# A change to a kernel

A Trainium2 kernel in Tile. Each change is traced through the code before it is run; then its result is given, and at the end why.

## The inputs

From the reference program:

~~~python
D_MODEL = 1024
BATCH = 1
SEQ = 2048
DEPTH = 1
N_Q_HEADS = 16
N_KV_HEADS = 2
HEAD_DIM = 64
Q_GROUP = N_Q_HEADS // N_KV_HEADS
ATTN_WIDTH = N_Q_HEADS * HEAD_DIM
KV_WIDTH = N_KV_HEADS * HEAD_DIM
WINDOW = 128
BLOCK = 128
NEG_INF = -1e30
NUM_BUCKETS = 32
MAX_DISTANCE = 128
POOL_WINDOWS = (2, 4, 8, 16)
N_POOL_GROUPS = 4
POOL_WIDTH = D_MODEL
POOL_GROUP_WIDTH = POOL_WIDTH // N_POOL_GROUPS
DEEPNORM_ALPHA = (2 * DEPTH) ** 0.25
DEEPNORM_BETA = (8 * DEPTH) ** -0.25
LN_EPS = 1e-5
SPLITS = (ATTN_WIDTH, KV_WIDTH, KV_WIDTH, ATTN_WIDTH, POOL_WIDTH, POOL_WIDTH, D_MODEL, D_MODEL)
IN_WIDTH = sum(SPLITS)
kernel_name = "hybrid_swa_sink_pool_deepnorm_adaln"
_drawn_inputs = setup_inputs
def setup_inputs(seed: int = 0) -> dict:
    key = jax.random.key(seed)
    ks = jax.random.split(key, 16)
    f32 = jnp.float32
    n = lambda k, shape: jax.random.normal(k, shape, f32)
    return {
        "x": n(ks[0], (BATCH, SEQ, D_MODEL)),
        "c": n(ks[1], (BATCH, D_MODEL)),
        "rel_bias": 0.5 * n(ks[2], (NUM_BUCKETS, N_Q_HEADS)),
        "w_ada": 0.1 * D_MODEL ** -0.5 * n(ks[3], (DEPTH, D_MODEL, 3 * D_MODEL)),
        "b_ada": 0.01 * n(ks[4], (DEPTH, 3 * D_MODEL)),
        "w_in": D_MODEL ** -0.5 * n(ks[5], (DEPTH, D_MODEL, IN_WIDTH)),
        "sinks": n(ks[6], (DEPTH, N_Q_HEADS)),
        "w_pool_mix": POOL_GROUP_WIDTH ** -0.5 * n(ks[7], (DEPTH, N_POOL_GROUPS, POOL_GROUP_WIDTH, POOL_GROUP_WIDTH)),
        "pool_scale": 1.0 + 0.1 * n(ks[8], (DEPTH, POOL_WIDTH)),
        "w_attn_proj": DEEPNORM_BETA * ATTN_WIDTH ** -0.5 * n(ks[9], (DEPTH, ATTN_WIDTH, D_MODEL)),
        "w_pool_proj": DEEPNORM_BETA * POOL_WIDTH ** -0.5 * n(ks[10], (DEPTH, POOL_WIDTH, D_MODEL)),
        "w_out": DEEPNORM_BETA * D_MODEL ** -0.5 * n(ks[11], (DEPTH, D_MODEL, D_MODEL)),
        "ln_gain": 1.0 + 0.02 * n(ks[12], (DEPTH, D_MODEL)),
        "ln_bias": 0.02 * n(ks[13], (DEPTH, D_MODEL)),
    }
def setup_inputs(seed=0):
    import zlib
    import numpy as np
    out = dict(_drawn_inputs(seed))
    spreads = {}
    factors = {'c': 4.439,
     'rel_bias': 8.0,
     'w_ada': 4.447,
     'b_ada': 8.0,
     'sinks': 8.0,
     'pool_scale': 7.063,
     'w_attn_proj': 3.191,
     'ln_gain': 2.89,
     'ln_bias': 2.747}
    for name, (base, spread) in spreads.items():
        noise = np.random.default_rng([zlib.crc32(name.encode()), seed]).standard_normal(out[name].shape)
        drawn = base * np.exp(spread * noise) if base else spread * noise
        out[name] = __import__('jax').numpy.asarray(drawn.astype(out[name].dtype))
    for name, factor in factors.items():
        out[name] = (out[name] * factor).astype(out[name].dtype)
    return out
~~~

## The kernel

This version passes the check below. Parts that the changes do not touch are left out, as marked.

~~~python
import math
from contextlib import ExitStack
import numpy as np
import concourse.bass as bass
import concourse.tile as tile
from concourse import mybir
from concourse.masks import make_identity
from concourse._compat import with_exitstack
F32 = mybir.dt.float32
F32R = mybir.dt.float32r
AF = mybir.ActivationFunctionType
ALU = mybir.AluOpType
PSUM = bass.MemoryType.PSUM
DRAM = bass.MemoryType.DRAM
P = 128
D = 1024
S = 2048
KT = D // P
CH = 512
NCH = S // CH
NB = CH // P
HEADS = 16
HD = 64
# ... lines 24 to 47 left out
def kernel_body(
# ... lines 49 to 55 left out
    wadat: bass.AP,
    wada: bass.AP,
# ... lines 58 to 61 left out
    mix: bass.AP,
    pscale: bass.AP,
    wap: bass.AP,
    wpp: bass.AP,
    wout: bass.AP,
    gain: bass.AP,
    lnb: bass.AP,
    out: bass.AP,
):
    nc = tc.nc
    pe, act, dve, pool, sp = (Ordered(tc, e) for e in (nc.tensor, nc.scalar, nc.vector, nc.gpsimd, nc.sync))
    dp = ctx.enter_context(tc.tile_pool(name="dp", bufs=1, space=DRAM))
    cp = ctx.enter_context(tc.tile_pool(name="cp", bufs=1))
    ps = ctx.enter_context(tc.tile_pool(name="ps", bufs=1, space=PSUM))
# ... lines 76 to 82 stand in the diff
    psc = cp.tile([P, KT], F32, name="psc")
    carry = cp.tile([P, KT, 16], F32, name="carry")
    fix = cp.tile([P, 4, 16], F32, name="fix")
    mhalf = cp.tile([P, 1], F32, name="mhalf")
    warm = cp.tile([P, 1], F32, name="warm")
    wmix_d = dp.tile([KT, P, 2, KT, P], F32, name="wmix_d")
    e_d = dp.tile([HEADS, ET], F32, name="e_d")
    e_rep = dp.tile([P, HEADS, ET], F32, name="e_rep")
    gate_d = dp.tile([KT, P], F32, name="gate_d")
    set_names = ("B11", "T1", "T2", "B21", "T3", "B22", "T4", "B12")
    def set_store(name):
        return {n: dp.tile([2, P, 2, CH], F32, name=f"{name}_{n}") for n in set_names}
    def split_store(name):
        return {n: dp.tile([4, P, 2, CH], F32, name=f"{name}_{n}_split") for n in set_names}
    b12_d = dp.tile([2, P, 2, CH], F32, name="b12_d")
# ... lines 98 to 102 left out
    gates_d = {n: dp.tile([2, KT, 2, P, CH], F32, name=f"{n}_d") for n in ("ag", "pg", "ma", "mp")}
    y_d = dp.tile([S // P, P, KT, P], F32, name="y_d")
    def as32(ap):
        return ap.bitcast(F32)
    def low(engine, dst, src, hi):
        engine.tensor_tensor(dst, src, as32(hi), ALU.subtract)
    def mm(*args, **kw):
        pe.matmul(*args, **kw)
    def mm3(acc, whi, wlo, uhi, ulo, start, stop, **kw):
        mm(acc, whi, uhi, start=start, stop=False, **kw)
        mm(acc, whi, ulo, start=False, stop=False, **kw)
        mm(acc, wlo, uhi, start=False, stop=stop, **kw)
    def bank(tag="mm"):
        return ps.tile([P, CH], F32, tag=tag, bufs={"mm": 4, "lg": 2, "pt": 1, "pv": 1}[tag], name=tag)
    class Pools:
        def __init__(self, name, **bufs):
            self.name, self.bufs = name, bufs
        def __enter__(self):
            self.stack = ExitStack()
            self.t = self.stack.enter_context(tc.tile_pool(name=self.name, bufs=1, reuse_waits="tile"))
# ... lines 123 to 125 left out
        def weights(self):
            return wp.tile([P, 3, CH], F32, tag="W", bufs=2, name="W")
        def last(self, own):
            return (self.t if own else wp).tile([P, CH], F32, tag="A22", bufs=2, name="A22")
        def split(self):
            return wp.tile([P, D], F32R, tag="wset", bufs=4, name="w_set")
        def spare(self, dt=F32):
            return self.t.tile([P, D], dt, tag="spare", bufs=self.bufs["spare"], name="spare")
        def c(self, name="c", dt=F32, tag="c"):
            return self.t.tile([P, CH], dt, tag=tag, bufs=self.bufs[tag], name=name)
        def p(self, name):
            return self.c(name, tag="p")
    def split_set(name, i, src, n=1, eng=None):
        a, d = eng or (nc.scalar, nc.vector)
        t = sets[name]
        dst = t[:, i : i + n]
        hi, lo = dst[:, :, 0, :], dst[:, :, 1, :]
# ... lines 143 to 146 left out
    def build(ph, name, half, src):
        r = ph.spare()
        nc.sync.dma_start(r, src[half].rearrange("p a b -> p (a b)"))
        split_set(name, 2 * half, r.rearrange("p (a b) -> p a b", a=2), 2)
    def fill_set(name, half, src, eng=None):
        dst = as32(sets[name][:, 2 * half : 2 * half + 2])
        (eng or nc.sync).dma_start(dst, src[2 * half : 2 * half + 2].rearrange("i p h c -> p i h c"))
    def put(store, name, i, src):
        sp.dma_start(store[name][i // 2, :, i % 2, :], src)
    def kept_parts(ph, dst, src):
# ... lines 157 to 161 left out
        def keep():
            for h in range(2):
                sp.dma_start(dst[:, h, :], as32(t[h]))
        return split, keep
    def sums_to(ph, store, i, load, work, b12):
# ... lines 167 to 169 left out
        def fetch():
            b.extend((ph.spare(), ph.spare()))
            for r in range(2):
                load(b[r], r)
        def sub(out, a, c):
            return lambda: pool.tensor_tensor(x(*out), x(*a), x(*c), ALU.subtract)
        todo = [(0, fetch), (3, lambda: work(b[0], 0)), (3.5, lambda: work(b[1], 1))]
        todo += [(at, sub(*z)) for at, z in (
# ... lines 178 to 182 left out
        for at, name, z in (
            (4, "B11", (0, 0)), (4.7, "B12", (0, 1)), (5.4, "B21", (1, 0)), (6.1, "B22", (1, 1)),
            (8.5, "T1", (0, 1)), (10, "T2", (1, 1)), (11.5, "T4", (1, 0)), (13, "T3", (0, 0)),
        ):
            if b12 or name != "B12":
                split, keep = kept_parts(ph, store[name][i], lambda z=z: x(*z))
                todo += [(at, split), (at + 1, keep)]
        return sorted(todo, key=lambda t: t[0])
    def resplit(ph, name, half):
        r = []
        def fetch():
            r.append(ph.spare())
            sp.dma_start(r[0], ain_d[0][name][half].rearrange("p a b -> p (a b)"))
        todo = [(0, fetch)]
        for j in range(2):
            split, keep = kept_parts(ph, ain0_d[name][2 * half + j], lambda j=j: r[0][:, j * CH : (j + 1) * CH])
            todo += [(3 + j, split), (4 + j, keep)]
        return todo
    class Quad:
        def __init__(self, srcs, consume):
            self.srcs, self.consume = srcs, consume
        def load(self, ph, own, q=nc.sync, e=nc.gpsimd):
            self.w, self.a22 = ph.weights(), ph.last(own)
            x = self.w
# ... lines 207 to 221 stand in the diff
            return self.w[:, 0:2]
        def third(self):
            return self.w[:, 0:3:2]
    def halves(hi, lo):
        return [(hi[:, x * CH : (x + 1) * CH], lo[:, x * CH : (x + 1) * CH]) for x in range(2)]
    def by_two(t):
        return t.rearrange("p (a c) -> p a c", a=2)
    def pair_split(ph, raw, a=nc.scalar, d=nc.vector):
        hi, lo = ph.split(), ph.split()
        a.copy(by_two(hi), raw)
        low(d, by_two(lo), raw, by_two(hi))
        return halves(hi, lo)
    def half_split(ph, raw):
        s = ph.split()
# ... lines 236 to 239 left out
    def product(acc, w, name, first=False, i0=0, i1=4):
        t = sets[name]
        hi, lo = w
        for i in range(i0, i1):
            cols = slice(i * P, (i + 1) * P)
            mm3(
                acc,
                hi[:, cols],
                lo[:, cols],
                t[:, i, 0, :],
                t[:, i, 1, :],
                first and i == 0,
# ... lines 252 to 254 left out
    def front(ph, q, tick):
        w = pair_split(ph, q.first())
        q.mid()
        a, b = bank(), bank()
        product(a, w[0], "B11", True)
        tick()
        product(b, w[1], "T1", True)
        tick()
        return a, b, None, None
    def back(ph, grp, opened, nxt, own, tick):
        st = []
        for q, (a, b, c, w) in zip(grp, opened):
# ... lines 267 to 269 left out
            if w is None:
                w = pair_split(ph, q.second())
                q.late()
            if c is None:
                c = bank("lg")
                product(c, w[1], "T2", True)
            tick()
            nc.vector.tensor_tensor(u2, c, u2, ALU.add)
            nc.gpsimd.tensor_tensor(p5, p5, u2, ALU.add)
            product(a, w[0], "B21")
            tick()
            q.consume(ph, 0, 0, a)
            st.append((q, b, c, u2, p5))
        for x, (q, b, c, u2, p5) in enumerate(st):
            w = pair_split(ph, q.third())
            if x < len(nxt):
                nxt[x].load(ph, own)
            product(c, w[1], "T3", True)
            tick()
            nc.vector.tensor_tensor(p5, c, p5, ALU.add)
            q.consume(ph, 1, 1, p5)
            product(b, w[0], "B22")
            tick()
            c12 = ph.c("c12")
            nc.vector.tensor_tensor(c12, b, u2, ALU.add)
            q.consume(ph, 0, 1, c12)
        for q in nxt[len(st) :]:
            q.load(ph, own)
        for q, b, c, u2, p5 in st:
            w = half_split(ph, q.a22)
            product(c, w, "T4")
            tick()
            nc.vector.tensor_tensor(u2, c, u2, ALU.add)
            q.consume(ph, 1, 0, u2)
    now, due = [0], []
    def defer(ticks, f):
        due.append((now[0] + ticks, len(due), f))
# ... lines 307 to 311 left out
    def ring(ph, groups, opened, hooks, nxt, after):
        pos = [0, 0]
        def tick():
            for f in hooks.get((pos[0], pos[1]), ()):
                f()
            for f in hooks.get((pos[0] - len(groups), pos[1]), ()):
# ... lines 318 to 321 left out
        for gi, grp in enumerate(groups):
            pos[:] = [gi, 0]
            own = gi % 2 == 0 and gi + 1 < len(groups)
            back(ph, grp, opened, (groups + [nxt])[gi + 1], own, tick)
            if gi + 1 < len(groups):
                opened = [front(ph, q, tick) for q in groups[gi + 1]]
# ... lines 328 to 331 left out
    def steps(hooks, groups, start, todo):
        sizes = [5 * len(g) + 2 * len(n) for g, n in zip(groups, groups[1:] + [[]])]
        for offset, f in todo:
            gi, at = 0, int(start + offset)
            while at >= sizes[gi]:
                at -= sizes[gi]
                gi += 1
            hooks.setdefault((gi, at), []).append(f)
    PLAN = (
        (0, "B11", 0), (1, "B11", 1), (2, "T1", 0), (4, "T1", 1), (5, "T2", 0), (6, "T2", 1), (8, "B21", 0),
        (9, "B21", 1), (11, "T3", 0), (12, "T3", 1), (14, "B22", 0), (15, "B22", 1), (17, "T4", 0), (18, "T4", 1),
# ... lines 343 to 348 left out
    def planned(hooks, ph, store, last):
        for p, name, half in PLAN:
            if (p < 14) != last:
                continue
            key = (-1, p) if last else (0, p - 14)
            hooks.setdefault(key, []).append(lambda name=name, half=half: set_half(ph, name, half, store))
        return hooks
    def kv_quad(s):
        vts = []
        def consume(ph, mi, t, src):
            if mi == 0:
                take_k(s, t, src)
            else:
                vt = ph.c("vt")
                nc.scalar.copy(vt, src)
                vts.append((t, vt))
        def turn(i):
            if s > 0 and i == 0:
                nc.vector.tensor_copy(vv[:, 0], vv[:, 2 * NB])
            turn_v(*vts[i])
        return Quad((win[TK], win[TV]), consume), turn
    def gate_quad(s, name, base, m, kind):
        def consume(ph, mi, t, src):
            g = ph.c("sig")
            nc.scalar.activation(g, src, AF.Sigmoid)
            if kind == "silu":
                nc.vector.tensor_tensor(g, g, src, ALU.mult)
            elif kind == "scaled":
                nc.vector.scalar_tensor_tensor(g, src, psc[:, m + mi : m + mi + 1], g, ALU.mult, ALU.mult)
            defer(2, lambda: sp.dma_start(gates_d[name][s, m + mi, t], g))
        return Quad((win[base + m], win[base + m + 1]), consume)
    def wide(ph, i):
        return ph.t.tile([P, D], F32, tag=f"wide{i}", bufs=1, name=f"wide{i}")
    def attn_quad(s, m):
        def consume(ph, mi, t, src):
# ... lines 384 to 388 left out
            nc.vector.tensor_tensor(ta[k][:, t * CH : (t + 1) * CH], src, g, ALU.mult)
        return Quad((wap[m], wap[m + 1]), consume)
    def pool_quad(s, m):
        def consume(ph, mi, t, src):
            g = ph.c("gp")
            nc.sync.dma_start(g, gates_d["mp"][s, m + mi, t])
            nc.vector.tensor_tensor(g, src, g, ALU.mult)
            dst = ta[m + mi][:, t * CH : (t + 1) * CH]
            nc.gpsimd.tensor_tensor(dst, g, dst, ALU.add)
            k = 8 * s + 4 * t
            nc.gpsimd.dma_start(
                y_d[k : k + 4, :, m + mi, :].rearrange("s p q -> p s q"), dst.rearrange("p (s q) -> p s q", s=4)
# ... lines 401 to 403 left out
    def load_z(ph, row):
        if row < S // P:
            zs[row] = [wide(ph, 2 + row % 6), 0]
            sp.dma_start(zs[row][0], xr[row * P : (row + 1) * P, :])
    def norm_row(ph, row, z):
        def small(name):
            return ph.t.tile([P, 1], F32, tag=name, bufs=2, name=name)
        total, mean, down, rs = (small(x) for x in ("total", "mean", "down", "rs"))
        def sums():
            act.activation(z, z, AF.Copy, accum_out=total)
        def squares():
            dve.tensor_scalar(mean, total, 1.0 / D, None, ALU.mult)
            dve.tensor_scalar(down, total, -1.0 / D, None, ALU.mult)
            act.activation(ph.spare(), z, AF.Square, bias=down, accum_out=rs)
        def power():
            dve.tensor_scalar(rs, rs, 1.0 / D, EPS, ALU.mult, ALU.add)
            pool.tensor_tensor(rs, rs, mhalf, ALU.pow)
            dve.scalar_tensor_tensor(z, z, mean, vec["gain"], ALU.subtract, ALU.mult)
        def scale():
            dve.scalar_tensor_tensor(z, z, rs, vec["lnb"], ALU.mult, ALU.add)
        def store():
            sp.dma_start(out[row * P : (row + 1) * P, :], z)
            defer(3, lambda: load_z(ph, row + 6))
        for at, f in ((1, sums), (2, squares), (3, power), (4, scale), (5, store)):
# ... lines 428 to 437 left out
    def turn_v(t, vt):
# ... lines 439 to 441 left out
        dst = vv[:, 1 + NB * t : 1 + NB * (t + 1)]
# ... lines 443 to 445 left out
    def take_k(s, t, kp):
# ... lines 447 to 449 left out
        for kv in range(2):
            src = kp[kv * HD : kv * HD + HD, :]
            for half in (kv, 1 - kv):
                dst = kk[half * HD : half * HD + HD, kv, :, c0 : c0 + CH]
# ... lines 454 to 474 left out
    def projection(us):
        acc = bank()
        def part(w, k0, k1):
            hi, lo = w
            for k in range(k0, k1):
                u = us[k // 4][:, k % 4]
                cols = slice(k * P, (k + 1) * P)
# ... lines 482 to 496 left out
    def attention(ph, s, q0, nxt):
# ... lines 498 to 546 left out
        def pool_diff(m, cur, acc):
            pl = cur[:, 16:]
# ... lines 549 to 554 left out
        def finish(kind, store, m, t, src, gate):
# ... lines 556 to 569 left out
            b11, t1, b21 = kept[kind, 0, 0], kept[kind, 0, 1], kept[kind, 1, 0]
# ... lines 571 to 573 left out
            later(store, "T4", i, b21)
            pool.tensor_tensor(b11, t1, b11, ALU.subtract)
            later(store, "T3", i, b11)
        def score_mms(j, b, q, qs):
            k0 = P if s == 0 and b == 0 else 0
            lg = bank("lg").rearrange("p (h k) -> p h k", h=2)
            for h in range(2):
                for hl in range(2):
                    mm(
                        lg[:, h, k0:],
                        qs[:, h, q * P : (q + 1) * P],
                        kk[:, j // 4, hl, b * P + k0 : (b + 2) * P],
# ... lines 586 to 588 left out
            return lg, k0
        def turn_mms(L, k0):
            pt = ps.tile([P, 2, 2, P], F32, tag="pt", bufs=1, name="pt")
            for hf in range(k0 // P, 2):
                for h in range(2):
                    pe.transpose(pt[:, hf, h, :], L[:, h, hf * P : (hf + 1) * P], ident)
            return pt
        def value_mms(j, b, k0, pth, ptl):
            pv = bank("pv")[:, 0 : 2 * P].rearrange("p (h q) -> p h q", h=2)
            todo = [(hf, x) for hf in range(k0 // P, 2) for x in (pth, ptl)]
            for n, (hf, x) in enumerate(todo):
                mm(pv, vv[:, b + hf, j // 4, :], x[:, hf], start=n == 0, stop=n == len(todo) - 1)
            return pv
        slots = []
        for j in range(KT):
            slots += [("mix", j, 0), ("mix", j, 1)]
            if j + 1 < KT:
                slots += [("q", j + 1, 0), ("q", j + 1, 1)]
        N = KT * 2 * NB
        U = 2 * NB
        def stage(kind, half, t):
            return tp.tile([P, CH], F32, tag=f"{kind}{half}{t}", bufs=1, name=f"{kind}{half}{t}")
# ... lines 611 to 613 left out
        tiles = {0: fetch(*slots[0][:2])}
        parts, accs, sums = {}, {}, {}
        lgs, exps, Ls, pvs, outs, ags, pgs = {}, {}, {}, {}, {}, {}, {}
        opened = []
# ... lines 618 to 620 left out
        def early_hi(x, which):
            hi, lo = ph.split(), ph.split()
            pre[x, which] = hi, lo
            act.copy(by_two(hi), nxt_group[x].first())
        def early_lo(x, which):
            hi, lo = pre[x, which]
            low(dve, by_two(lo), nxt_group[x].first(), by_two(hi))
            if which:
                nxt_group[x].late()
        def pair(x, which):
            return halves(*pre[x, which])
        def fill_one(n):
            x = (n - 60) // 2 if n < 64 else (n - 64) // 2
            if n < 64:
                if n % 2 == 0:
                    opened.append([bank(), bank(), None, None])
                k = (n - 60) % 3 == 0
                product(opened[x][k], pair(x, 0)[k], "T1" if k else "B11", True)
            elif n % 2 == 0 and x < 2:
                opened[x][2:] = [bank("lg"), pair(x, 1)]
                product(opened[x][2], pair(x, 1)[1], "T2", True)
        for n in range(N + 5):
            j, t, b = n // U, n // NB % 2, n % NB
            if n < N:
                lgs[n] = score_mms(j, n % U, b, qs[j, t])
            pt = None
            if n - 2 in Ls:
                L, k0 = Ls.pop(n - 2)
                pt = turn_mms(L, k0)
# ... lines 650 to 652 left out
            if n - 3 in pvs:
                pv = pvs.pop(n - 3)
                jj, tt, bb = (n - 3) // U, (n - 3) // NB % 2, (n - 3) % NB
                if bb == 0:
                    outs[jj, tt] = tp.tile([P, CH], F32, tag="o", bufs=2, name="o")
                if bb == 1:
                    ags[jj, tt] = ld("ag", gates_d["ag"][s, jj, tt])
                o2 = tp.tile([HD, 2, P], F32, tag="o2", bufs=2, name="o2")
                act.copy(o2, pv[HD:])
                for h in range(2):
                    dve.tensor_tensor(
                        outs[jj, tt][h * HD : (h + 1) * HD, bb * P : (bb + 1) * P], pv[0:HD, h, :], o2[:, h, :], ALU.add
# ... lines 665 to 668 left out
            if pt is not None:
                h0 = k0 // P
                pth = tp.tile([P, 2, 2, P], F32R, tag="pth", bufs=2, name="pth")
                ptl = tp.tile([P, 2, 2, P], F32R, tag="ptl", bufs=2, name="ptl")
                act.copy(pth[:, h0:], pt[:, h0:])
            if n < N:
                lg, c0 = lgs.pop(n)
                L = tp.tile([P, 2, 260], F32, tag="L", bufs=3, name="L")
                nm = tp.tile([P, 2], F32, tag="nm", bufs=4, name="nm")
                sm = tp.tile([P, 2], F32, tag="sm", bufs=4, name="sm")
                act.copy(L[:, :, 256], nsink[:, 2 * j : 2 * j + 2])
                for h in range(2):
                    dve.tensor_tensor_reduce(
                        L[:, h, c0:256],
                        lg[:, h, c0:],
# ... lines 684 to 686 left out
                        ALU.add,
# ... lines 688 to 699 left out
            if pt is not None:
                low(dve, ptl[:, h0:], pt[:, h0:], pth[:, h0:])
            if n - 1 in exps:
                E, e0, sm = exps.pop(n - 1)
                dve.tensor_scalar(E[:, 1, e0:256], E[:, 1, e0:256], sm[:, 1:2], None, ALU.mult)
                Ls[n - 1] = (E, e0)
            i = n // 2
            if i < len(slots):
                kind, m, st = slots[i]
                if n % 2 == 0:
                    accs[kind, m, st], parts[i] = projection(us[st])
                parts[i](tiles[i // 2][1:], 4 * (n % 2), 4 * (n % 2) + 4)
            elif n >= 60:
                fill_one(n)
            if pt is not None:
# ... lines 715 to 718 left out
            if w in tiles and tiles[w][0] is not None:
# ... lines 720 to 724 left out
            if n % U == 2 and j + 1 < KT:
                bts[j + 1] = bias_tile(j + 1)
            for st in range(2):
                if n % U == 6 + 2 * st - (U if st else 0) and (m := j + 1 - st) < KT and ("q", m, st) in accs:
# ... lines 729 to 732 left out
            for at, x, which in ((57, 0, 0), (60, 1, 0), (62, 0, 1), (64, 1, 1)):
                if n == at:
                    early_hi(x, which)
                if n == at + 1:
                    early_lo(x, which)
            if n in (59, 62):
                nxt_group[n // 62].mid()
            for st in range(2):
                if n % U == 3 + 2 * st and (j, st) in sums:
                    pgs[j, st] = ld("pg", gates_d["pg"][s, j, st])
                if n % U == ((4, 6 + (j + 1 < KT))[st]) and (j, st) in sums:
                    pl = pool_diff(j, sums.pop((j, st)), accs.pop(("mix", j, st)))
                    finish("p", pin_d[s], j, st, pl, pgs.pop((j, st)))
            for st in range(2):
                if n % U == 2 + 2 * st and ("mix", j, st) in accs:
                    sums[j, st] = pool_sums(j, st, accs["mix", j, st])
            for x in [x for x in outs if n == x[0] * U + x[1] * NB + NB + 2]:
                finish("a", ain_d[s], *x, outs.pop(x), ags.pop(x))
            if n in (26, 42):
                fill_set("T1", n // 42, nxt_store["T1"], sp)
            for start, name in ((57, "B11"), (58, "B21"), (59, "T2"), (61, "B22")):
                if n == start:
                    for half in range(2):
                        fill_set(name, half, nxt_store[name], sp)
            if n == 51:
                for q in nxt_group:
                    q.load(ph, False)
        for what in puts:
            put(*what)
        return opened
    make_identity(nc, ident)
    nc.vector.memset(mhalf, -0.5)
    nc.vector.memset(carry, 0.0)
    for g, w in enumerate(POOL_W):
        nc.vector.memset(fix[:, g, :], 1.0)
        for i in range(w - 1):
            nc.vector.memset(fix[:, g, i : i + 1], w / (i + 1.0))
    nc.scalar.activation(warm, mhalf, AF.Sigmoid)
    def fold_parts(ph, g):
        m, r, w = [], [], []
        def fetch(half):
            if half == 0:
                r.append(ph.c("mr"))
                sp.dma_start(r[0], mix[g])
            r.append(ph.spare())
            sp.dma_start(r[-1], wpt[g, half])
# ... lines 779 to 785 stand in the diff
            act.copy(w[0], r[-1])
            low(dve, w[1], r[-1], w[0])
        def fold(half):
            mhi, mlo = m
            hi, lo = w
            for i in range(0, 4, 2):
                acc = bank("pt" if i else "pv").rearrange("p (e c) -> p e c", e=2)
                for e in range(2):
                    for ct in range(2):
                        a0 = ct * CH + (i + e) * P
                        cols = slice(ct * 256, (ct + 1) * 256)
                        mm3(acc[:, e], hi[:, a0 : a0 + P], lo[:, a0 : a0 + P], mhi[:, cols], mlo[:, cols], ct == 0, ct == 1)
                src = acc.rearrange("p e (m d) -> p e m d", m=2)
                st = [ph.c(n, F32R).rearrange("p (m e d) -> p m e d", m=2, e=2) for n in ("st_hi", "st_lo")]
                by = [x.rearrange("p m e d -> p e m d") for x in st]
                nc.scalar.copy(by[0], src)
                low(nc.vector, by[1], src, by[0])
                k = 4 * half + i
                for hl in range(2):
                    dst = wmix_d[2 * g : 2 * g + 2, :, hl, k : k + 2, :].rearrange("m p k d -> p m k d")
                    nc.gpsimd.dma_start(dst, as32(st[hl]))
        return (
            (0, lambda: fetch(0)),
            (1, lambda: split(0)),
            (2, lambda: (fold(0), fetch(1))),
            (3, lambda: split(1)),
            (4, lambda: fold(1)),
        )
    def modulate(u, k):
        dve.tensor_scalar(u, u, mod[:, 8 + k : 9 + k], mod[:, k : k + 1], ALU.mult, ALU.add)
    def gate_quads(s):
        kv, turn = kv_quad(s)
        quads = [kv]
        for name, base, kind in (("ag", TAG, "silu"), ("pg", TPG, "scaled"), ("ma", TMA, ""), ("mp", TMP, "")):
            for m in range(0, KT, 2):
                quads.append(gate_quad(s, name, base, m, kind))
        groups = [quads[i : i + 2] for i in range(0, 14, 2)] + [quads[14:15], quads[15:17]]
        return groups, turn
    def cols(t, n):
        return t[:, n * CH : (n + 1) * CH]
    def gate_modulation(ph, m, cb):
        wa = []
        def fetch():
            wa.append(ph.spare())
            sp.dma_start(wa[0], wada[m])
        def work():
            dve.tensor_tensor_reduce(
# ... lines 833 to 846 stand in the diff
        act.dma_start(psc, pscale)
        act.dma_start(nsink, sinks.partition_broadcast(P))
        act.activation(sg, ct, AF.Sigmoid)
# ... lines 850 to 970 stand in the diff
            at(3 + j // 2, 3 + 5 * (j % 2), lambda j=j: spread_bias(j))
        for i in range(4):
            ks = (i, 4 + i)
            todo = sums_to(
                ph,
                u1_d,
                i,
                lambda x, r, ks=ks: sp.dma_start(x, xt[1, ks[r]]),
# ... lines 979 to 988 stand in the diff
        return ring(ph, groups, opened, hooks, [], lambda tick: first_q(ph, tick))
    def second_phase(ph, opened, groups, turn):
        hooks = {(1, 1 + 2 * i): [lambda i=i: turn(i)] for i in range(2)}
        for p, name, half in ((0, "T3", 0), (1, "T3", 1), (3, "T4", 0), (5, "T4", 1)):
            hooks.setdefault((0, p), []).append(lambda name=name, half=half: fill_set(name, half, u1_d[name]))
        cb = ph.t.tile([P, D], F32, tag="cb", bufs=1, name="cb")
        def gate_rows():
            nc.scalar.dma_start(gate_d.rearrange("k p -> p k"), mod[:, 16:24], allow_slow_non_contiguous=True)
            nc.scalar.dma_start(cb, gate_d.rearrange("k p -> (k p)").partition_broadcast(P))
        hooks[(0, 2)] = [gate_rows]
        def load_wo(x, k):
            for n in range(2):
                sp.dma_start(cols(x, n), wout[k, n])
        halves_of = [(name, half) for name in set_names[:-1] for half in range(2)]
        for i in range(4):
            ks = (i, 4 + i)
            todo = sums_to(
                ph,
                wo_d,
                i,
                lambda x, r, ks=ks: load_wo(x, ks[r]),
                lambda x, r: dve.tensor_tensor(x, x, cb, ALU.mult),
                False,
            )
            steps(hooks, groups, 5 + 26.5 * i, todo)
            for n in range(4):
                if halves_of:
                    steps(hooks, groups, 19 + 26.5 * i + 2.6 * n, resplit(ph, *halves_of.pop(0)))
        for half in range(2):
            hooks.setdefault((-1, 3 + half), []).append(lambda half=half: fill_set("T2", half, u1_d["B12"]))
        return ring(ph, groups, opened, hooks, [], lambda tick: first_q(ph, tick))
    def pairs(make):
# ... lines 1021 to 1036 stand in the diff
    with Pools("a0") as ph:
        gates1 = gate_quads(1)
        opened = attention(ph, 0, q0, (u1_d, gates1[0][0]))
    with Pools("g1", spare=2, p=4, c=5) as ph:
        late_sets(ph.t, "T4", "T3")
        q0 = second_phase(ph, opened, *gates1)
    with Pools("a1") as ph:
        attn0 = pairs(lambda m: attn_quad(0, m))
        opened = attention(ph, 1, q0, (ain0_d, attn0[0]))
    kv_stack.close()
    ta, vec = {}, {}
    with Pools("mix", spare=2, p=4, c=5) as ph:
        late_sets(ph.t, "T3", "T4")
        for k in range(4, KT):
            ta[k] = wide(ph, k)
        phases = []
        for s in range(2):
            phases.append((pairs(lambda m, s=s: attn_quad(s, m)) if s else attn0, ain_d[s]))
            phases.append((pairs(lambda m, s=s: pool_quad(s, m)), pin_d[s]))
        outs = [out_quad(k) for k in range(0, S // P, 2)]
        phases.append(([outs[i : i + 2] for i in range(0, 8, 2)], wo_d))
        for i, (groups, store) in enumerate(phases):
            hooks = {}
            if i == 0:
                for p, name, half in ((0, "T3", 0), (1, "T3", 1), (3, "T4", 0), (5, "T4", 1)):
                    hooks.setdefault((0, p), []).append(lambda name=name, half=half: fill_set(name, half, ain0_d[name]))
            else:
                planned(hooks, ph, store, False)
            after, nxt = None, []
            if i + 1 < len(phases):
                planned(hooks, ph, phases[i + 1][1], True)
# ... lines 1068 to 1077 left out
            opened = ring(ph, groups, opened, hooks, nxt, after)
_INS = ['xt', 'xr', 'c', 'ccol', 'relT', 'wadat', 'wada', 'bada', 'win', 'wpt', 'sinks', 'mix', 'pscale', 'wap', 'wpp', 'wout', 'gain', 'lnb']
_OUT = (S, D)
def kernel(**inputs):
    import concourse.bacc as _bacc
    import concourse.tile as _tile
    from concourse.bass_utils import run_bass_kernel_spmd as _run
    a = {k: np.asarray(v) for k, v in inputs.items()}
    x = a["x"][0]
    wi = a["w_in"][0]
    def m_tiles(w, order=range(KT)):
        return w.reshape(KT, P, -1, P)[list(order)].transpose(2, 1, 0, 3).reshape(-1, P, D)
    by_halves = (0, 2, 4, 6, 1, 3, 5, 7)
    pin = 2 * D + 2 * P
    laid = {
        "xt": x.reshape(2, 2, CH, KT, P).transpose(0, 3, 4, 1, 2).reshape(2, KT, P, 2 * CH),
        "xr": x,
# ... lines 1095 to 1101 stand in the diff
        "wpt": wi[:, pin : pin + D].T.reshape(4, 2, P, 2, CH).transpose(0, 3, 2, 1, 4).reshape(4, 2, P, D),
        "sinks": a["sinks"][0],
        "mix": a["w_pool_mix"][0].reshape(4, 2, P, 256).transpose(0, 2, 1, 3).reshape(4, P, 512),
        "pscale": a["pool_scale"][0].reshape(KT, P).T,
        "wap": m_tiles(a["w_attn_proj"][0], by_halves),
        "wpp": m_tiles(a["w_pool_proj"][0], by_halves),
        "wout": a["w_out"][0].reshape(KT, P, 2, CH).transpose(0, 2, 1, 3),
        "gain": a["ln_gain"][0],
        "lnb": a["ln_bias"][0],
    }
    nc = _bacc.Bacc("TRN2", target_bir_lowering=False, num_devices=1)
    arrays, args = {}, []
    for name in _INS:
        v = np.ascontiguousarray(laid[name])
        arrays[f"in_{name}_dram"] = v
        args.append(nc.dram_tensor(f"in_{name}_dram", v.shape, mybir.dt.from_np(v.dtype), kind="ExternalInput").ap())
    args.append(nc.dram_tensor("out_0_dram", _OUT, F32, kind="ExternalOutput").ap())
# ... lines 1119 to 1121 left out
    return r.results[0]["out_0_dram"].reshape(1, S, D)
~~~

## The check

Each version is built for the chip and then run in the instruction-level simulator with its race detector on. The run must end, and the outputs must be finite and agree with the reference within bounds. A version can fail by a data race, a semaphore race, a deadlock, NaN or inf, wrong values, a read of memory that it has not written, or a refusal by the build. The simulator fills memory that was never written with NaN and refuses most reads of bytes that still belong to an earlier tile. Tile gives a tile its slot at its first write; tiles of one tag take their slots in the order in which the code first writes them, while other ready work may be reordered; a deadlock over slots is found when the kernel is built.

## Change 1, to the kernel above

~~~diff
--- before.py
+++ after.py
@@ -76,7 +76,7 @@
     wp = ctx.enter_context(tc.tile_pool(name="wp", bufs=1))
     def set_tile(pl, n):
         return pl.tile([P, 4, 2, CH], F32R, tag=f"set_{n}", name=f"set_{n}")
-    sets = {n: set_tile(cp, n) for n in ("B11", "T1", "T2", "B21", "B22")}
+    sets = {n: set_tile(cp, n) for n in ("B11", "T1", "T2", "B21")}
     ident = cp.tile([P, P], F32, name="ident")
     mod = cp.tile([P, 24], F32, name="mod")
     nsink = cp.tile([P, HEADS], F32, name="nsink")
@@ -207,15 +207,18 @@
             q.dma_start(x[:, 2, :], self.srcs[1][:, 0:CH])
             q.dma_start(self.a22, self.srcs[1][:, CH:])
             q.dma_start(x[:, 0, :], self.srcs[0][:, 0:CH])
-            e.tensor_tensor(x[:, 1, :], x[:, 2, :], self.a22, ALU.add)
+            if e is not None:
+                self.sum1(e)
+        def sum1(self, e):
+            e.tensor_tensor(self.w[:, 1, :], self.w[:, 2, :], self.a22, ALU.add)
         def mid(self, q=nc.gpsimd, e=nc.gpsimd):
             x = self.w
             e.tensor_tensor(x[:, 1, :], x[:, 1, :], x[:, 0, :], ALU.subtract)
             e.tensor_tensor(x[:, 2, :], x[:, 0, :], x[:, 2, :], ALU.subtract)
             q.dma_start(x[:, 0, :], self.srcs[0][:, CH:])
-        def late(self):
+        def late(self, e=nc.gpsimd):
             x = self.w
-            nc.gpsimd.tensor_tensor(x[:, 0, :], x[:, 0, :], x[:, 1, :], ALU.subtract)
+            e.tensor_tensor(x[:, 0, :], x[:, 0, :], x[:, 1, :], ALU.subtract)
         def first(self):
             return self.w[:, 0:2]
         def second(self):
@@ -779,7 +782,7 @@
         def split(half):
             if half == 0:
                 for n in ("mhi", "mlo"):
-                    m.append(ph.t.tile([P, CH], F32R, tag="A22", bufs=2, name=n))
+                    m.append(wp.tile([P, CH], F32R, tag="A22", bufs=2, name=n))
                 act.copy(m[0], r[0])
                 low(dve, m[1], r[0], m[0])
             w[:] = ph.split(), ph.split()
@@ -833,14 +836,17 @@
                 wa[0], wa[0], cb, 1.0, mod[:, m : m + 1], ALU.mult, ALU.add, mod[:, m : m + 1]
             )
         return (0, fetch), (3, work)
-    def head(ph, places):
+    def head(ph):
         ct = ph.t.tile([P, KT], F32, tag="ct", bufs=1, name="ct")
         sg = ph.t.tile([P, KT], F32, tag="sg", bufs=1, name="sg")
         cb = ph.t.tile([P, D], F32, tag="cb", bufs=1, name="cb")
-        count = [0]
-        def place():
-            count[0] += 1
-            return places[(count[0] - 1) % len(places)]
+        big = kvp.tile([P, 4 * (P + 2 * CH)], F32, tag="kk", name="head_kk")
+        small = kvp.tile([P, 2 * (2 * NB + 1) * P], F32, tag="vv", name="head_vv")
+        early = [pl.tile([P, 4 * D], F32, tag=f"set_{n}", name=f"head_{n}") for n, pl in (("B22", cp), ("T3", ph.t), ("T4", ph.t))]
+        places = [t[:, i * D : (i + 1) * D] for t in (*early, big) for i in range(4)]
+        ws = [places[2 * k : 2 * k + 2] for k in range(KT)]
+        late = [small[:, i * D : (i + 1) * D] for i in range(2)]
+        by_pe = KT + 6
         sp.dma_start(ct, ccol)
         sp.dma_start(cb, c.partition_broadcast(P))
         act.dma_start(mod, bada)
@@ -850,121 +856,123 @@
         dve.tensor_tensor(ct, ct, sg, ALU.mult)
         dve.tensor_scalar(mod[:, KT:], mod[:, KT:], 1.0, None, ALU.add)
         dve.tensor_scalar(nsink, nsink, -1.0, None, ALU.mult)
-        cg = [t for t in (places[5][:, 0:CH], places[5][:, CH:])]
-        for h in range(2):
-            act.activation(cg[h], cols(cb, h), AF.Sigmoid)
-            dve.tensor_tensor(cols(cb, h), cols(cb, h), cg[h], ALU.mult)
-        ws, xs, ts = {}, {}, {}
-        by_pe = (0, 4, 1, 5, 2, 6)
-        def load_w(k):
-            ws[k] = place(), place()
-            sp.dma_start(ws[k][0], (wadat if k in by_pe else wada)[k])
-            sp.dma_start(ws[k][1], wada[KT + k])
-        def load_x(k):
-            if k in (0, 1, 6):
-                t = ph.spare()
+        act.activation(late[0], cb, AF.Sigmoid)
+        dve.tensor_tensor(cb, cb, late[0], ALU.mult)
+        xs, ts, sums, starts = {}, {}, {}, []
+        def load(k):
+            for w, m in zip(ws[k], (k, KT + k)):
+                sp.dma_start(w, (wadat if m < by_pe else wada)[m])
+            if k in (0, 1, 6, 7):
+                t = ph.spare() if k < 2 else late[k - 6]
                 xs[k] = cols(t, 0), cols(t, 1)
                 sp.dma_start(t, xt[0, k])
                 return
-            xs[k] = [ph.p("x") if k in (4, 5, 7) else ph.c("x") for h in range(2)]
+            if k < 4:
+                xs[k] = [ph.c("x") for h in range(2)]
+            else:
+                xs[k] = [big[:, 4 * D :] if k == 5 else ph.c("x"), ph.last(True)]
             for h, x in enumerate(xs[k]):
                 sp.dma_start(x, cols(xt[0, k], h))
-        sums = {}
         def pe_modulation(k):
-            if k not in by_pe:
-                return
-            sums[k] = bank(("pv", "pt", "lg", "lg")[by_pe.index(k) % 4])
-            for i in range(KT):
-                mm(sums[k][:, 0:1], ws[k][0][:, i * P : (i + 1) * P], ct[:, i : i + 1], start=i == 0, stop=i == KT - 1)
+            sums[k] = bank(("pv", "pt", "lg", "lg")[k % 4])
+            for n, m in enumerate((k, KT + k)):
+                if m < by_pe:
+                    for i in range(KT):
+                        mm(
+                            sums[k][:, n : n + 1],
+                            ws[k][n][:, i * P : (i + 1) * P],
+                            ct[:, i : i + 1],
+                            start=i == 0,
+                            stop=i == KT - 1,
+                        )
         def modulation(k):
-            for m, wa in ((KT + k, ws[k][1]), (k, ws[k][0])):
-                if m in by_pe:
-                    dve.tensor_tensor(mod[:, k : k + 1], mod[:, k : k + 1], sums[k][:, 0:1], ALU.add)
-                else:
-                    dve.tensor_tensor_reduce(
-                        wa, wa, cb, 1.0, mod[:, m : m + 1], ALU.mult, ALU.add, mod[:, m : m + 1]
-                    )
             m = KT + k
+            if m < by_pe:
+                both = mod.rearrange("p (a k) -> p a k", a=3)[:, 0:2, k]
+                dve.tensor_tensor(both, both, sums[k][:, 0:2], ALU.add)
+            else:
+                w = ws[k][1]
+                dve.tensor_tensor_reduce(w, w, cb, 1.0, mod[:, m : m + 1], ALU.mult, ALU.add, mod[:, m : m + 1])
+                dve.tensor_tensor(mod[:, k : k + 1], mod[:, k : k + 1], sums[k][:, 0:1], ALU.add)
             for x in xs[k]:
                 act.activation(x, x, AF.Identity, bias=mod[:, k : k + 1], scale=mod[:, m : m + 1])
         def minus(dst, a, b):
-            pool.tensor_tensor(dst, a, b, ALU.subtract)
+            dve.tensor_tensor(dst, a, b, ALU.subtract)
         def parts(name, i, src):
             split_set(name, i, src, eng=(act, dve))
+        def upper(i):
+            pe_modulation(i)
+            modulation(i)
+            b11, b12 = xs[i]
+            t = ts[i] = ph.p("t")
+            parts("B11", i, b11)
+            minus(t, b12, b11)
+            pool.dma_start(b12_d[i // 2, :, i % 2, :], b12)
+            parts("T1", i, t)
+        def lower(i):
+            pe_modulation(4 + i)
+            modulation(4 + i)
+            b21, b22 = xs[4 + i]
+            parts("B21", i, b21)
+            minus(ts[i], b22, ts[i])
+            parts("T2", i, ts[i])
         def rest_sums(i):
-            b11, b12 = xs[i]
-            b21, t = xs[4 + i][0], ts[i]
-            pool.dma_start(b12_d[i // 2, :, i % 2, :], b12)
-            minus(b11, t, b11)
-            minus(b21, b21, t)
-        def rest_parts(i):
-            parts("B22", i, xs[4 + i][1])
-            parts("T3", i, xs[i][0])
-            parts("T4", i, xs[4 + i][0])
+            minus(xs[i][0], ts[i], xs[i][0])
+            minus(xs[4 + i][0], xs[4 + i][0], ts[i])
         groups, turn = gate_quads(0)
         grp = groups[0]
-        starts = []
-        opened = [(bank(), bank(), None, None) for q in grp]
+        opened = [[bank(), bank(), None, None] for q in grp]
         def products(i):
             for w, (a, b, _, _) in zip(starts, opened):
                 product(a, w[0], "B11", True, i, i + 1)
                 product(b, w[1], "T1", True, i, i + 1)
-        load_w(0)
-        load_x(0)
-        load_w(4)
-        load_x(4)
+        for k in range(KT):
+            load(k)
+            if k < 2:
+                grp[k].load(ph, False, sp, None)
+        upper(0)
+        upper(1)
         for q in grp:
-            q.load(ph, False, sp, pool)
-        load_w(1)
-        load_x(1)
-        pe_modulation(0)
-        pe_modulation(4)
-        modulation(0)
-        load_w(5)
-        load_x(5)
-        for i in range(4):
-            t = ts[i] = ph.last(True)
-            minus(t, xs[i][1], xs[i][0])
-            parts("B11", i, xs[i][0])
-            if i > 0:
-                rest_sums(i - 1)
-            modulation(4 + i)
-            if i == 0:
-                load_w(2)
-                load_x(2)
-            if i == 1:
-                load_w(3)
-                load_x(3)
-            parts("T1", i, t)
-            minus(t, xs[4 + i][1], t)
-            if i < 3:
-                pe_modulation(i + 1)
-                pe_modulation(i + 5)
-            parts("B21", i, xs[4 + i][0])
-            if i == 0:
-                for q in grp:
-                    starts.append(pair_split(ph, q.first(), act, dve))
-            if i in (1, 2):
-                grp[i - 1].mid(pool, pool)
-            products(i)
-            if i < 3:
-                modulation(i + 1)
-            if i < 2:
-                load_w(6 + i)
-            parts("T2", i, t)
-            if i > 0:
-                rest_parts(i - 1)
-            if i == 1:
-                load_x(6)
-                load_x(7)
+            q.sum1(dve)
+            starts.append(pair_split(ph, q.first(), act, dve))
+        upper(2)
+        products(0)
+        for q in grp:
+            q.mid(pool, pool)
+        upper(3)
+        products(1)
+        lower(0)
+        products(2)
+        lower(1)
+        products(3)
+        rest_sums(0)
+        lower(2)
+        rest_sums(1)
+        for x, q in enumerate(grp):
+            if x:
+                lower(3)
+            opened[x][3] = pair_split(ph, q.second(), act, dve)
+            q.late(pool)
         rest_sums(3)
-        return groups, turn, opened, cb, lambda: rest_parts(3)
+        rest_sums(2)
+        late_sets(cp, "B22")
+        late_sets(ph.t, "T3", "T4")
+        parts("T4", 1, xs[5][0])
+        rest = [
+            lambda name=name, src=src, ks=ks: [parts(name, i, src(i)) for i in ks]
+            for name, src, ks in (
+                ("T3", lambda i: xs[i][0], range(4)),
+                ("B22", lambda i: xs[4 + i][1], range(4)),
+                ("T4", lambda i: xs[4 + i][0], (0, 2, 3)),
+            )
+        ]
+        return groups, turn, opened, cb, rest
     def first_phase(ph, groups, turn, opened, cb, rest):
         hooks = {}
         def at(group, pos, f):
             hooks.setdefault((group, pos), []).append(f)
         for g in range(4):
-            steps(hooks, groups, 28 * g, fold_parts(ph, g))
+            steps(hooks, groups, 28 * g + 14, fold_parts(ph, g))
         for i in range(2):
             at(1, 1 + 2 * i, lambda i=i: turn(i))
         for j in range(KT):
@@ -979,10 +987,11 @@
                 lambda x, r, ks=ks: modulate(x, ks[r]),
                 True,
             )
-            steps(hooks, groups, 28 * i + 5, todo)
+            steps(hooks, groups, 28 * i + 1, todo)
         for i in range(8):
-            steps(hooks, groups, 28 * (i // 2) + 21 + i % 2, gate_modulation(ph, 2 * KT + i, cb))
-        at(0, 1, rest)
+            steps(hooks, groups, 28 * (i // 2) + 20 + i % 2, gate_modulation(ph, 2 * KT + i, cb))
+        for n, f in zip((1, 2, 4), rest):
+            at(0, n, f)
         at(0, 3, lambda: bias_rows(ph))
         for half in range(2):
             at(-1, 3 + half, lambda half=half: build(ph, "T2", half, b12_d))
@@ -1021,16 +1030,11 @@
         return [[make(m), make(m + 2)] for m in (0, 4)]
     kv_stack = ExitStack()
     kvp = kv_stack.enter_context(tc.tile_pool(name="kvp", bufs=1))
-    def places():
-        big = kvp.tile([P, 4 * (P + 2 * CH)], F32, tag="kk", name="head_kk")
-        small = kvp.tile([P, 2 * (2 * NB + 1) * P], F32, tag="vv", name="head_vv")
-        return [t[:, i * D : (i + 1) * D] for t, n in ((big, 4), (small, 2)) for i in range(n)]
     def late_sets(pl, *names):
         for n in names:
             sets[n] = set_tile(pl, n)
     with Pools("g0", spare=2, p=4, c=5) as ph:
-        late_sets(ph.t, "T4", "T3")
-        started = head(ph, places())
+        started = head(ph)
         kk = kvp.tile([P, 2, 2, P + 2 * CH], F32R, tag="kk", name="kk")
         vv = kvp.tile([P, 2 * NB + 1, 2, P], F32R, tag="vv", name="vv")
         q0 = first_phase(ph, *started)
@@ -1095,7 +1099,7 @@
         "c": a["c"][0],
         "ccol": a["c"][0].reshape(KT, P).T,
         "relT": a["rel_bias"].T,
-        "wadat": m_tiles(a["w_ada"][0][:, : 8 * P]),
+        "wadat": m_tiles(a["w_ada"][0][:, : 14 * P]),
         "wada": a["w_ada"][0].T.reshape(24, P, D),
         "bada": a["b_ada"][0].reshape(24, P).T,
         "win": np.concatenate([m_tiles(wi[:, :pin]), m_tiles(wi[:, pin + D :])]),
~~~

### Trace

1. The diff in order.
- `sets` loses B22, which is now made late from `cp` under tag `set_B22`.
- `Quad`: `load` can skip its sum, `sum1` is new, and `late` takes an engine.
- `fold_parts`: `mhi` and `mlo` move from `ph.t` tag A22 to `wp` tag A22 (bufs=2).
- `head`: weight rows live in `head_B22`, `head_T3`, `head_T4`, `head_kk`; x tiles in spare, c, `ph.t` A22, `head_kk` and `head_vv`. PE makes 14 of 16 modulation columns in banks pv, pt, lg, lg. `opened[x][3]` is prefilled and `rest` has three parts.
- `first_phase`: fold starts at 28g+14, sums at 28i+1, gate modulation at 28(i//2)+20+i%2, and `rest` at ticks 1, 2, 4.
- `places()` goes, and `wadat` grows to 14 blocks.

2. Sizes. `head_B22` is [P, 4096] F32 = 16384 bytes and `set_tile` is 4·2·512·4 = 16384 bytes, so slots match. `head_kk` has 4608 columns: four rows of 1024 plus 512 for `big[:, 4 * D :]`. `head_vv` has 2304, and `late` takes 2048. `places` holds 16 rows and `ws` takes exactly 16. No large growth follows.

3. Modulation. For m < 14, `load` reads `wadat[m]`, and the host builds 14 blocks, so m=13 is in range; m=14, 15 read `wada`. Do two groups in one bank spoil each other? Column n=0 finishes its eight matmuls before n=1 starts. By the Trainium skill's PSUM page, `first_mm` clears bits and not data, so column 0 survives. `both` is mod columns k and 8+k, shape [P, 2], matching `sums[k][:, 0:2]`; one input is in PSUM. For k=6, 7 column 8+k comes from the VectorE reduce and column k from PE. Correct values.

4. Slots in `head`. spare: k=0, 1 (2 of 2). c: k=2, 3 take four and k=4 one (5 of 5). `ph.t` A22: k=4, 5 (2 of 2). p: `ts` takes 4 of 4. W and `wp` A22: two quads, 2 of 2. wset: `starts` takes 4, and `opened[x][3]` takes 4 more after `products(3)`, the last reader of `starts`. No cycle here.

5. Hand-over to group 0. `back` skips `second` and `late` since w is set, and opens bank lg for T2. Ticks 0 to 3 lie in the first loop, 4 to 7 in the second, 8 and 9 in the T4 loop. T3 parts at tick 1 precede the T3 product, B22 at tick 2 precedes its product after tick 4, and T4 at tick 4 precedes tick 8's product. `kk` is written after tick 1; the last reader of `head_kk`, `parts("T4", 1, xs[5][0])`, stands in `head`. `vv` is turned at (1,1), after T4 parts have read `late`. Group 0 loads next quads into `ph.t` A22 after tick 3, when B22 parts at tick 2 have read `xs[4][1]` and `xs[5][1]`.

6. At (0,1) the sums `fetch` is listed before the T3 parts, so new spare tiles are written in code before `xs[0][0]` and `xs[1][0]` are read. Can this block? The fetch DMA waits on the sync queue, while T3 parts run on ScalarE and VectorE and need only data already loaded. They release the slots, so this closes.

7. Where does the fold land? There are 1 + 4·4 = 17 quads: groups 0 to 6 are pairs, group 7 is `quads[14:15]`, group 8 is `quads[15:17]`. `sizes` is 14 for groups 0 to 5 (84 in all), 10 + 2·1 = 12 for group 6, 5 + 2·2 = 9 for group 7, and 10 for group 8.
- g=0: start 14 gives (1,0).
- g=1: start 42 gives (3,0).
- g=2: start 70 gives (5,0).
- g=3: start 98 gives 98 − 84 − 12 = 2, so (7,2).

8. First trip, g=0. `split(0)` at (1,1) writes `mhi` and `mlo` to `wp` A22. Group 1's own a22 tiles are in `ph.t`, loaded under group 0 with own True. Group 2's quads load into `wp` A22 (own False) only after tick 3, hence behind both m tiles in tag order. `fold(1)` at (1,4) ends the m tiles and depends on none of those loads. The loads wait and then proceed. Groups 3 and 5 repeat this.

9. Last trip, g=3, in group 7 with one quad. In `back` the first loop uses ticks 0 and 1. The second loop has x=0 only: `nxt[x].load(ph, own)` for group 8's first quad comes before tick 2. `own` is `7 % 2 == 0`, False, so `self.a22` is `wp` A22: one of two slots. Ticks 2 and 3 follow, and only then does `for q in nxt[len(st) :]` load group 8's second quad.

10. Hooks: (7,2) fetch(0), (7,3) split(0), (7,4) fold(0) with fetch(1), (7,5) split(1), (7,6) fold(1). At (7,3) the code first writes `mhi`, which takes the second slot, then `mlo`, which needs a third. Could an earlier holder free one? Group 6's a22 tiles are already gone after its T4 loop, and group 7's is in `ph.t`. The two holders are group 8's first a22 and `mhi`.

11. Who frees them?
- `mhi` is last read by `fold(1)`, and every fold also reads `mlo`. It cannot be released before `mlo` is written.
- Group 8's first a22 is last read by `half_split(ph, q.a22)` in group 8's T4 loop.

12. Could that `half_split` be scheduled ahead of `mlo`? It needs a wset tile, and wset tiles are first written in code order. Before it come the `pair_split` tiles of group 8's second quad, whose `first()` needs `load`'s sum over that quad's a22. That a22 is a `wp` A22 tile first written after `mlo`, so it queues behind `mlo` by tag order. Thus `mlo` waits on `half_split`, `half_split` on the second quad's split, that on its a22, and that on `mlo`. The cycle needs nothing from the left-out `Ordered` class or from engine timing.

13. Is the old placement different? There fold g=3 started at 84, (6,0), with m tiles in `ph.t` A22. Group 6's a22 tiles were in `wp` (loaded under group 5), and group 7's load came after tick 3, behind the m tiles. Both slots were free at (6,1). The even/odd flip therefore holds for three folds and breaks for the fourth, because groups 6 and 7 have 12 and 9 ticks instead of 14.

14. Remaining places. The last gate modulation starts at 105 and works at 108, and the last sums end near 100, both below 115 ticks, so `steps` stays in range. Whether `kept_parts` uses c tiles is left out; the finding does not rest on it.

15. Weighing. The arithmetic, the matmul groups and the hand-over of kk, vv and B22 hold. The slot cycle on `wp` tag A22 in group 7 is certain on every schedule and is found at the build, before any value exists. The forecast is a deadlock.

Verdict before the run: it deadlocks (chance of passing: 4 in 100).

### Result

The version deadlocked.

~~~text
DeadlockException: Deadlock detected!
Tile W_3606 (needed by I-3607, InstDMACopy from kernel.py::516) is waiting for a slot of tag 'W' (without tag= or offset=, a tile's tag is its name) of pool 'wp' (bufs=2); all of that tag's slots are held by W_3058, W_3114.
Tile mlo_3100 (needed by I-3102, InstTensorTensor from kernel.py::46) is waiting for a slot of tag 'A22' of pool 'wp' (bufs=2); all of that tag's slots are held by A22_3059, mhi_3099.
If the tiles on a line above must be live at the same time, raise bufs= for their tag or give some of them another tag.
  line 1123, in kernel: with _tile.TileContext(nc) as tc:
~~~

## Trying a fix

Steps 9 to 12 found this. `A22_3059` is the `wp` tile of group 8's first quad, loaded before tick (7,2); `mhi_3099` follows at (7,3), and `mlo_3100`, needed by I-3102, finds both slots of tag A22 taken. `W_3606`, behind `W_3058` and `W_3114`, likely waits downstream.

~~~diff
--- before.py
+++ after.py
@@ -783,5 +783,5 @@
             if half == 0:
                 for n in ("mhi", "mlo"):
-                    m.append(wp.tile([P, CH], F32R, tag="A22", bufs=2, name=n))
+                    m.append((ph.t if g == 3 else wp).tile([P, CH], F32R, tag="A22", bufs=2, name=n))
                 act.copy(m[0], r[0])
                 low(dve, m[1], r[0], m[0])
@@ -973,5 +973,5 @@
             hooks.setdefault((group, pos), []).append(f)
         for g in range(4):
-            steps(hooks, groups, 28 * g + 14, fold_parts(ph, g))
+            steps(hooks, groups, 28 * g + 14 + g // 3, fold_parts(ph, g))
         for i in range(2):
             at(1, 1 + 2 * i, lambda i=i: turn(i))
~~~

Fold 3 now splits at (7,4), after group 7's only `half_split` has read its `ph.t` A22 tile, so both slots there come free and group 8 keeps `wp` A22. Folds 0 to 2 stay put. The fold ends at tick 103, before the gate fetch at 104, and uses at most two wset tiles beside a front's two. No space is added. The left-out use of c tiles and a fault hidden in the new `head` remain the risks. Chance of passing: 77 in 100.

The patched version passed the check.

The pass confirms the forecast: with the fourth fold's m tiles in `ph.t` and its start at tick 99, the build finds no slot deadlock and the values agree; nothing was run on a chip. The patch cures the fault. It gives up the move to `wp` for that fold only and starts it one tick later. The two hunks ran together, so neither is proven alone or shown to be needed. The c tiles and the new `head` held in this run. No other printed place needs the same mend.

## Why change 1 failed

The rule that decides comes from the message and the check: a tile waits while all slots of its tag are held, and tiles of one tag are first written in code order. Where a tag has only two slots, two temporaries that are read together must therefore both get slots before a prefetched tile takes one that is freed only behind them.

Before the change, the fourth fold started at tick 84 with its m tiles in `ph.t`'s A22. At (6,1) both of those slots were free, and group 7's load into that tag came later.

On a chip. The build stops while the instructions are being ordered, so no program exists and nothing reaches a chip.

The trace in hindsight. The forecast was right. Step 7 decided it by placing the fourth fold at (7,2), and steps 9 to 12 found the holders that the message prints. Step 12's chain through the second quad agrees with `W_3114` being numbered after `mhi_3099`, though the message does not print that chain. Step 14 left `kept_parts` open because its lines are left out, and nothing rested on it. The patched version keeps the modulation matmuls, the `head_kk` hand-over and the `rest` hooks at ticks 1, 2 and 4, so the conclusions of steps 3, 5 and 6 hold in the simulator.

To carry over. When temporaries move to a tag shared with prefetched tiles, place every scheduled use by its group sizes, including the short last groups, and check that the slots left by prefetched tiles are enough for all temporaries needed together, or that those tiles can be released without waiting on the temporaries.
